# A change to a kernel

A Trainium2 kernel in Tile. Each change is traced through the code before it is run; then its result is given, and at the end why.

## The inputs

From the reference program:

~~~python
D_MODEL = 1024
BATCH = 1
SEQ = 512
DEPTH = 2
CTX_LEN = 256
GRID_W = 64
N_MIXERS = 4
MLP_HIDDEN = 4 * D_MODEL
N_MOD = 6
NORM_EPS = 1e-6
NEG_INF = -1e30
ATTN_HEADS = 16
ATTN_KV_HEADS = 4
ATTN_GROUP = ATTN_HEADS // ATTN_KV_HEADS
HEAD_DIM = D_MODEL // ATTN_HEADS
WINDOW = 128
ATTN_BLOCK = 128
ROPE_BASE = 10000.0
ROPE_AXIS_DIM = HEAD_DIM // 2
ROPE_FREQS = ROPE_AXIS_DIM // 2
GLA_HEADS = 4
GLA_KEY_DIM = D_MODEL // 2
GLA_VAL_DIM = D_MODEL
GLA_DK = GLA_KEY_DIM // GLA_HEADS
GLA_DV = GLA_VAL_DIM // GLA_HEADS
GLA_GATE_RANK = 16
GLA_TAU = 16.0
SCAN_CHUNK = 64
RWKV_HEAD_SIZE = 64
RWKV_HEADS = D_MODEL // RWKV_HEAD_SIZE
RWKV_DECAY_RANK = 64
RWKV_AAA_RANK = 64
RWKV_GATE_RANK = 128
RWKV_LN_EPS = 64e-5
L2_EPS = 1e-12
HGRN_EXPAND = 128
HGRN_HEADS = D_MODEL // HGRN_EXPAND
HGRN_FORGET_DIM = HGRN_HEADS * HGRN_EXPAND
HGRN_IN_DIM = D_MODEL // HGRN_HEADS
N_ATTN_LAYERS = (DEPTH + 3) // N_MIXERS
N_GLA_LAYERS = (DEPTH + 2) // N_MIXERS
DEPTH_2 = 1
CHUNK = 64
def setup_inputs(seed=0):
    out = dict(first_inputs(seed))
    for name, value in second_inputs(seed + 1).items():
        if name != "x":
            out[name + "_2"] = value
    return out
def setup_inputs(seed=0):
    import zlib
    import numpy as np
    out = dict(_drawn_inputs(seed))
    spreads = {}
    factors = {'g_post_mix': 3.098,
     'g_pre_mlp': 3.933,
     'g_post_mlp': 3.417,
     'attn_sink': 8.0,
     'gla_g_norm': 5.267,
     'mix_norm_gain_2': 5.508,
     'b_gate_2': 8.0,
     'q_gain_2': 8.0,
     'k_gain_2': 8.0,
     'rel_bias_2': 7.785,
     'ssm_lambda_re_2': 188.592,
     'ssm_lambda_im_2': 10.226,
     'ssm_log_step_2': 3.302,
     'ssm_b_re_2': 23.326,
     'ssm_b_im_2': 21.641,
     'ssm_c_re_2': 23.464,
     'ssm_c_im_2': 23.508,
     'b_glu_2': 36.629,
     'group_bias_2': 64.0,
     'expert_bias_2': 64.0,
     'ffn_norm_gain_2': 8.0}
    for name, (base, spread) in spreads.items():
        noise = np.random.default_rng([zlib.crc32(name.encode()), seed]).standard_normal(out[name].shape)
        drawn = base * np.exp(spread * noise) if base else spread * noise
        out[name] = jnp.asarray(drawn.astype(out[name].dtype))
    for name, factor in factors.items():
        out[name] = (out[name] * factor).astype(out[name].dtype)
    return out
~~~

## The kernel

This version passes the check below. Parts that the changes do not touch are left out, as marked.

~~~python
import math
from contextlib import ExitStack
import numpy as np
import concourse.bass as bass
import concourse.tile as tile
from concourse import mybir
from concourse.masks import make_identity
F32 = mybir.dt.float32
F32R = mybir.dt.float32r
BF = mybir.dt.bfloat16
I32 = mybir.dt.int32
U32 = mybir.dt.uint32
AF = mybir.ActivationFunctionType
ALU = mybir.AluOpType
AX = mybir.AxisListType
SP = mybir.EngineType.SP
P = 128
D = 1024
KC = 8
L = 512
NCTX = 256
NEG = -1e30
EPS = 1e-6
def _unit_in(w, c=256):
    k, n = w.shape
    return np.ascontiguousarray(
        w.reshape(k // P, P, n // c, c).transpose(2, 1, 0, 3).reshape(n // c, P, -1))
def _unit_out(w):
    k, n = w.shape
    return np.ascontiguousarray(
        w.reshape(k // 256, 2, P, n).transpose(0, 2, 1, 3).reshape(k // 256, P, -1))
def _cols(v):
    return np.ascontiguousarray(v.reshape(-1, P).T)
# ... lines 34 to 47 left out
    def __init__(self):
        self.parts, self.at, self.n = [], {}, 0
    def add(self, name, a):
        a = np.ascontiguousarray(a, np.float32).reshape(P, -1)
        self.at[name] = (self.n, a.shape[1])
        self.parts.append(a)
        self.n += a.shape[1]
    def array(self):
        return np.concatenate(self.parts, axis=1)
# ... lines 57 to 125 left out
class Kern:
    def __init__(self, tc, A, at):
        self.tc, self.nc, self.A, self.at = tc, tc.nc, A, at
        self.stack = ExitStack()
        e = self.stack.enter_context
        self.c = e(tc.tile_pool(name="const", bufs=1))
        self.w = e(tc.tile_pool(name="wstream", bufs=2))
        self.s = None
        self.t = e(tc.tile_pool(name="tiny", bufs=6))
        self.dram = e(tc.tile_pool(name="dram", bufs=1, space=bass.MemoryType.DRAM))
        self.p2 = e(tc.tile_pool(name="ps2", bufs=2, space=bass.MemoryType.PSUM))
        self.p1 = e(tc.tile_pool(name="ps1", bufs=4, space=bass.MemoryType.PSUM))
        nc = self.nc
        self.small = self.c.tile([P, A["small"].shape[1]], F32, name="small")
        nc.sync.dma_start(self.small, A["small"])
        self.ident = self.c.tile([P, P], F32, name="ident")
        make_identity(nc, self.ident)
        self.identb = self.c.tile([P, P], BF, name="identb")
# ... lines 144 to 146 left out
        self.mhalf = self.c.tile([P, 4], F32, name="mhalf")
        nc.vector.memset(self.mhalf, -0.5)
    def right(self, name, bufs=1):
        return self.tc.tile_pool(name=name, bufs=bufs, side=self.sides["right"])
    def left(self, name, bufs=1):
        return self.tc.tile_pool(name=name, bufs=bufs, side=self.sides["left"])
    def opened(self, pool):
        st = ExitStack()
        return st.enter_context(pool), st
    def scratch(self, side="right"):
        st = ExitStack()
        self.s = st.enter_context(self.tc.tile_pool(name="scratch", bufs=1, side=side))
        return st
    def residual(self, ctx):
        lat = self.stack.enter_context(self.left("xl"))
        return [(lat if i < 4 else ctx).tile([P, D], F32, name=self.nm("x")) for i in range(6)]
    def sm(self, name):
        a, n = self.at[name]
        return self.small[:, a:a + n]
    def nm(self, s):
        self.n += 1
        return f"{s}_{self.n}"
    def raw(self, ap, tag="raw"):
        r = self.w.tile([P, 2048], F32, tag=tag, name=self.nm("raw"))
        self.nc.sync.dma_start(r, ap)
        return r
    def unit(self, ap, r=None):
        r = self.raw(ap) if r is None else r
        hi = self.w.tile([P, 2048], F32R, tag="whi", name=self.nm("whi"))
        lo = self.w.tile([P, 2048], F32R, tag="wlo", name=self.nm("wlo"))
        self.nc.scalar.copy(hi, r)
        self.nc.vector.tensor_sub(lo, r, hi.bitcast(F32))
        return hi, lo
    def bank(self):
        return self.p1.tile([P, 512], F32, tag="b", name=self.nm("b"))
    def bank2(self):
        return self.p2.tile([P, 1024], F32, tag="b2", name=self.nm("b2"))
    def tiny(self, n, dt=F32):
        return self.t.tile([P, n], dt, tag=f"t{n}", name=self.nm("t"))
    def mm3(self, out, ah, al, bh, bl, start, stop):
        mm = self.nc.tensor.matmul
        mm(out, ah, bh, start=start, stop=False)
        mm(out, ah, bl, start=False, stop=False)
        mm(out, al, bh, start=False, stop=stop)
    def mm3s(self, outs, ah, al, bhs, bls, start, stop):
        mm = self.nc.tensor.matmul
        for o, b in zip(outs, bhs):
            mm(o, ah, b, start=start, stop=False)
        for o, b in zip(outs, bls):
            mm(o, ah, b, start=False, stop=False)
        for o, b in zip(outs, bhs):
            mm(o, al, b, start=False, stop=stop)
# ... lines 199 to 207 left out
        for _ in range(3):
# ... lines 209 to 212 left out
    def sumsq(self, x, n=D):
        ss = self.tiny(1)
        junk = self.s.tile([P, D], BF, tag="junk", name=self.nm("junk"))
        self.nc.scalar.activation(junk[:, :n], x, AF.Square, accum_out=ss)
        return ss
    def prenorm(self, x, scale, shift, h, col, wide=True):
# ... lines 219 to 221 left out
        xn = self.s.tile([P, D], F32, tag="xn", name=self.nm("xn"))
        nc.vector.tensor_scalar(xn, x, r, None, op0=ALU.mult)
        f = self.s.tile([P, KC, P], F32, tag="h", name=self.nm("h"))
# ... lines 225 to 239 left out
    def postnorm(self, x, y, gate):
        nc = self.nc
        ss2 = self.tiny(2)
        for n, b in enumerate(y):
            junk = self.s.tile([P, D], BF, tag="junk", name=self.nm("junk"))
# ... lines 245 to 248 left out
        for n, b in enumerate(y):
            d = slice(n * 512, n * 512 + 512)
            t = self.s.tile([P, 512], F32, tag="pn", name=self.nm("pn"), bufs=2)
            nc.vector.scalar_tensor_tensor(t, b, r, gate[:, d], op0=ALU.mult, op1=ALU.mult)
            nc.vector.tensor_add(x[:, d], x[:, d], t)
    def mod_init(self):
        nc = self.nc
        self.csil = self.c.tile([P, KC, 32], F32, name="csil")
        nc.vector.memset(self.csil, 0.0)
        nc.scalar.activation(self.csil[:, :, 0:2], self.sm("c").rearrange("p (k b) -> p k b", b=2), AF.Silu)
        self.modT = [self.c.tile([P, 48, 2], F32, name=f"modT{l}") for l in range(2)]
        self.aff = {}
    def mod_half(self, pool, l, m, half, tag="rows", raws=("raw", "raw"), own=None):
        nc = self.nc
        b = self.bank()
        for u in range(2):
            w = self.A[f"w_mod{l}"][4 * m + 2 * half + u]
            if own:
                r = own.tile([P, 2048], F32, tag="mraw", name=self.nm("raw"), bufs=4)
# ... lines 268 to 276 left out
        rows = pool.tile([P, 4, P], F32, tag=tag, name=self.nm("rows"), bufs=1)
# ... lines 278 to 287 left out
    def mod_affine(self, l, which, ks=slice(0, KC)):
        nc = self.nc
        m0 = 0 if which == "mix" else 3
        if (l, which) not in self.aff:
            self.aff[l, which] = [self.c.tile([P, 2, KC], F32, name=self.nm("aff")) for _ in range(2)]
        sc, sh = self.aff[l, which]
        gp = self.sm(f"g_pre_{which}{l}")
        at = lambda m: slice(8 * m + ks.start, 8 * m + ks.stop)
# ... lines 296 to 300 left out
    def mod_gate(self, l, which, b, pool):
        nc = self.nc
        m = 2 if which == "mix" else 5
        v = self.tiny(KC)
        nc.vector.tensor_mul(v, self.modT[l][:, 8 * m:8 * m + 8, b], self.sm(f"g_post_{which}{l}"))
        out = pool.tile([P, D], F32, tag=f"gate{b}", name=self.nm("gate"))
        ps = self.bank2()
        for k in range(KC):
            nc.tensor.matmul(ps[:, k * P:k * P + P], v[:, k:k + 1].to_broadcast([P, P]), self.ident,
                             start=True, stop=True)
        nc.scalar.copy(out, ps)
        return out
    def inproj(self, hs, unit, m, outs, kcs=KC):
        wh, wl = unit
        n = wh.shape[1] // kcs
        for kc in range(kcs):
            c = slice(kc * n + m * P, kc * n + m * P + P)
            self.mm3s(outs, wh[:, c], wl[:, c], [h[0][:, kc, :] for h in hs], [h[1][:, kc, :] for h in hs],
                      kc == 0, kc == kcs - 1)
    def natproj(self, h, t, unit, out, kcs=KC):
        wh, wl = unit
        n = wh.shape[1] // kcs
        d = slice(t * P, t * P + P)
        for kc in range(kcs):
            c = slice(kc * n, kc * n + n)
            self.mm3(out, h[0][:, kc, d], h[1][:, kc, d], wh[:, c], wl[:, c], kc == 0, kc == kcs - 1)
    def pair(self, pool, tag, shape):
        return tuple(pool.tile(shape, F32R, tag=tag + x, name=self.nm(tag)) for x in "hl")
def first_norm(K, h):
    nc, A = K.nc, K.A
    hi, lo = h
    K.mod_init()
    with K.left("start") as sp, K.scratch():
        xT = sp.tile([P, KC, NCTX + L], F32, name="xT")
        xs = []
        for i in range(6):
            xs.append(sp.tile([P, D], F32, tag="xi", name=K.nm("x"), bufs=6))
            nc.sync.dma_start(xs[i], A["ctx"][i] if i < 2 else A["x"][i - 2])
        def turned(i, x):
            r = K.rsqrt(K.sumsq(x), 1, D)
            nc.vector.tensor_scalar(x, x, r, None, op0=ALU.mult)
            b = K.bank2().rearrange("p (k t) -> p k t", k=KC)
            for kc in range(KC):
                nc.tensor.transpose(b[:, kc, :], x[:, kc * P:(kc + 1) * P], K.ident)
            nc.scalar.copy(xT[:, :, i * P:i * P + P], b)
        def affine(kc):
            f = xT[:, kc, :]
            nc.vector.tensor_scalar(f[:, :NCTX], f[:, :NCTX], sc[:, 1, kc:kc + 1], sh[:, 1, kc:kc + 1],
                                    op0=ALU.mult, op1=ALU.add)
            nc.scalar.activation(f[:, NCTX:], f[:, NCTX:], AF.Identity, scale=sc[:, 0, kc:kc + 1],
                                 bias=sh[:, 0, kc:kc + 1])
            nc.scalar.copy(hi[:, kc, :], f)
            nc.vector.tensor_sub(lo[:, kc, :], f, hi[:, kc, :].bitcast(F32))
# ... lines 354 to 366 left out
def layer0_attn(K):
    tc, nc, A = K.tc, K.nc, K.A
    st = ExitStack()
    rp = st.enter_context(K.right("rope"))
    rope = rp.tile([P, 2, L], F32, name="rope")
# ... lines 372 to 377 left out
    with ExitStack() as left:
        qp = left.enter_context(tc.tile_pool(name="qkv", bufs=1))
        Q = [qp.tile([P, NCTX + L], F32R, name=K.nm("Q")) for _ in range(16)]
        KH = [qp.tile([P, NCTX + L], F32R, name=K.nm("KH")) for _ in range(4)]
        KL = [qp.tile([P, NCTX + L], F32R, name=K.nm("KL")) for _ in range(4)]
        V = qp.tile([P, 6, 256], F32, name="v")
        mask = qp.tile([P, 2, P], BF, name="mask")
# ... lines 385 to 389 left out
        sk = qp.tile([P, 3, 16], BF, name="sk")
        sr = qp.tile([P, 16], F32, name="sr")
        sink3 = qp.tile([3, 16], BF, name="sink3")
        one3 = qp.tile([3, P], BF, name="one3")
# ... lines 394 to 401 left out
        with st:
            swap = [(i + 16) % 32 for i in range(32)]
            def qk_chunk(u, m, isq):
                b = K.bank2()
                K.inproj([hc, hl], u, m, [b[:, 0:NCTX], b[:, 512:1024]])
                s = 0.125 if isq else 1.0
                r = rp.tile([P, NCTX + L], F32, tag="r", name=K.nm("r"), bufs=2)
                t = rp.tile([P, L], F32, tag="rt", name=K.nm("rt"), bufs=2)
                nc.scalar.activation(r[:, :NCTX], b[:, :NCTX], AF.Copy, scale=s)
                nc.vector.stream_shuffle(t, b[:, 512:], swap)
                nc.vector.tensor_mul(t, t, rope[:, 1, :])
                nc.vector.scalar_tensor_tensor(r[:, NCTX:], b[:, 512:], s, rope[:, 0, :], op0=ALU.mult, op1=ALU.mult)
                nc.vector.scalar_tensor_tensor(r[:, NCTX:], t, s, r[:, NCTX:], op0=ALU.mult, op1=ALU.add)
                return r
# ... lines 416 to 437 left out
        K.ctx_pool, K.ctx_close = K.opened(K.right("xc"))
        K.opool = ExitStack()
        op = K.opool.enter_context(K.right("oT"))
        oc = op.tile([P, KC, NCTX], F32, name="oTc")
        ol = op.tile([P, KC, L], F32, name="oTl")
        mods = [(0, m, x) for m in (2, 3, 4, 5) for x in range(2)]
        mods += [(1, m, x) for m in (1, 0) for x in range(2)]
        with K.right("att", 2) as ap:
            def scores(qb, j):
# ... lines 447 to 455 left out
                if lat and j % 2 == 0:
                    three = K.w.tile([P, 2048], F32, tag="wlo", name=K.nm("p3"))[:, :1926]
                    three = three.rearrange("p (g n) -> p g n", g=3)
                for g in range(4):
                    h = 4 * j + g
                    S = K.bank2()
# ... lines 462 to 475 left out
                    elif lat or g % 2 == 0:
                        p = ap.tile([P, 642], F32, tag="p", name=K.nm("p"), bufs=10)
# ... lines 478 to 483 left out
                    yield
                done.append((qb, j, pr, den, [2 + w for w in range(w0, w1 + 1)] + [0, 1]))
            def values(*two):
                qb, j, _, _, tiles = two[0]
                nt = len(tiles)
                for _, _, _, den, _ in two:
                    nc.vector.reciprocal(den, den)
                O = K.bank()
                for c, kt in enumerate(tiles):
                    if c % 2 == 0:
                        n_t[0] += n_t[0] > 0
                        if n_t[0] % 3:
                            w = K.w.tile([P, 2048], F32, tag="whi", name=K.nm("pt"))
                        else:
                            w = ap.tile([P, 2048], F32, tag="pt", name=K.nm("pt"), bufs=1)
                    ts = []
                    for i, (_, _, pr, _, _) in enumerate(two):
                        T = K.bank()
                        for g in range(4):
                            nc.tensor.transpose(T[:, g * P:g * P + P], pr[g][:, c * P:c * P + P], K.ident)
                        x = (c % 2 * 2 + i) * 512
                        ts.append(w[:, x:x + 512])
                        if i:
                            nc.vector.tensor_copy(ts[i], T)
# ... lines 508 to 518 left out
                R = K.bank()
# ... lines 520 to 548 left out
def out_full(K, w_units, tiles, finish, side="right", pre=(), cut=KC - 1, loaded=None):
    nc = K.nc
    with K.tc.tile_pool(name="wres", bufs=1, side=K.sides[side]) as wp:
        def split(i, o, t):
            oh = wp.tile([P, KC, P], F32R, tag="oh", name=K.nm("oh"), bufs=2)
            ol = wp.tile([P, KC, P], F32R, tag="ol", name=K.nm("ol"), bufs=2)
            for kcs, x in o if isinstance(o, list) else [(slice(0, KC), o)]:
                nc.scalar.copy(oh[:, kcs], x[:, :, t * P:t * P + P])
                nc.vector.tensor_sub(ol[:, kcs], x[:, :, t * P:t * P + P], oh[:, kcs].bitcast(F32))
            return oh, ol
        us = [pre[u] if pre else K.unit(w_units[u]) for u in range(2)]
        now = split(*tiles[0])
        for u in range(2, 4):
            r = K.raw(w_units[u])
            hi, lo = (wp.tile([P, 2048], F32R, name=K.nm("wr")) for _ in range(2))
            nc.scalar.copy(hi, r)
            nc.vector.tensor_sub(lo, r, hi.bitcast(F32))
            us.append((hi, lo))
        us = [[x.rearrange("p (a b) -> p a b", a=2) for x in u] for u in us]
        if loaded:
            loaded()
        last = None
        for x, (i, _, _) in enumerate(tiles):
            oh, ol = now
            bs = [K.bank(), K.bank()]
            for kc in range(KC):
                wh, wl = us[kc // 2]
                n = [slice(0, 512), slice(512, 1024)]
                K.mm3s(bs, oh[:, kc, :], ol[:, kc, :], [wh[:, kc % 2, x] for x in n],
                       [wl[:, kc % 2, x] for x in n], kc == 0, kc == KC - 1)
                if kc == 0 and x + 1 < len(tiles):
                    now = split(*tiles[x + 1])
                if last and kc == cut:
# ... lines 582 to 584 left out
def mlp(K, l, hs, nts, finish, swap, side, split=False, filler=None):
    tc, nc, A = K.tc, K.nc, K.A
    NB = 16
    ntile = sum(nts)
    where = [(g, t) for g, n in enumerate(nts) for t in range(n)]
    with tc.tile_pool(name="mlp", bufs=1, side=side) as mp, tc.tile_pool(name="mlph", bufs=4, side=side) as hp:
        acc = [mp.tile([P, D], F32, name=K.nm("acc")) for _ in range(ntile)]
        hid = {}
        def first(b):
            u = K.unit(A[f"w_mlp_in{l}"][b])
            hid[b] = []
            for m in range(2):
# ... lines 597 to 604 left out
                for g, c, n, out in parts:
                    hh, hl = (x[:, c:c + n] for x in pairs[g])
                    f = hp.tile([P, nts[g] * P], F32, tag=f"hf{g}", name=K.nm("hf"), bufs=1)[:, :n]
# ... lines 608 to 610 left out
                    nc.vector.tensor_sub(hl, f, hh.bitcast(F32))
                hid[b].append(pairs)
        def second(blocks):
            us = [K.unit(A[f"w_mlp_out{l}"][b]) for b in blocks]
            ks = [(b, m) for b in blocks for m in range(2)]
            for i, (g, t) in enumerate(where):
                d = slice(t * P, t * P + P)
                bs = [K.bank(), K.bank()]
                for x, (b, m) in enumerate(ks):
# ... lines 620 to 622 left out
                    K.mm3s(bs, hh[:, d], hl[:, d], [wh[:, x] for x in n], [wl[:, x] for x in n],
                           x == 0, x == len(ks) - 1)
                for n in range(2):
                    a = acc[i][:, n * 512:n * 512 + 512]
                    if blocks[0] == 0:
                        nc.scalar.copy(a, bs[n])
                    else:
                        nc.vector.tensor_add(a, a, bs[n])
                if blocks[-1] == NB - 1 and i:
                    finish(i - 1, [acc[i - 1][:, :512], acc[i - 1][:, 512:]])
            if blocks[-1] == NB - 1:
                finish(i, [acc[i][:, :512], acc[i][:, 512:]])
        for b in range(NB):
            first(b)
            if 0 < b < NB - 1:
                second([b - 1])
            if filler and b == 1:
                z = hp.tile([P, nts[0] * P], F32, tag="hf0", name=K.nm("hf"), bufs=1)
# ... lines 641 to 644 left out
        swap()
        second([NB - 2, NB - 1])
def layer0(K):
    A = K.A
    oc, ol, w_o = layer0_attn(K)
    X = K.residual(K.ctx_pool)
# ... lines 651 to 655 left out
    pre = lambda i, sc, sh, wide=True: K.prenorm(X[i], sc[:, i // 4], sh[:, i // 4], h[i // 4], i % 4 * P, wide)
    with K.scratch(), K.right("gate") as gp:
        gates = []
        def finish(i, bs):
            if not gates:
                gates.extend(K.mod_gate(0, "mix", b, gp) for b in range(2))
            K.postnorm(X[i], bs, gates[i // 4])
            if i < 4:
                pre(i, sc, sh)
        def loads():
            for i, x in enumerate(X):
                K.nc.sync.dma_start(x, A["x"][i] if i < 4 else A["ctx"][i - 4])
        out_full(K, A["w_o0"], [(i, ol, i) for i in range(4)] + [(4 + i, oc, i) for i in range(2)], finish,
                 pre=w_o, loaded=loads)
    K.opool.close()
    h[1] = K.pair(h_close.enter_context(K.left("h1c")), "hc", [P, KC, NCTX])
    with K.scratch(), K.right("gate") as gp:
        for i in (4, 5):
            pre(i, sc, sh, False)
        gates2 = []
        def swap():
            gates2.extend(K.mod_gate(0, "mlp", b, gp) for b in range(2))
            h_close.close()
            hp, K.h_close = K.opened(K.left("h2l"))
            hcp, K.hc_close = K.opened(K.left("h2c"))
            h[:] = [K.pair(hp, "hl", [P, KC, L]), K.pair(hcp, "hc", [P, KC, NCTX])]
        def finish2(i, y):
            K.postnorm(X[i], y, gates2[i // 4])
            pre(i, sc1, sh1)
        mlp(K, 0, list(h), [4, 2], finish2, swap, "right")
    K.ctx_close.close()
    return X[:4], h
def layer1_mix(K, hl, hc):
    tc, nc, A = K.tc, K.nc, K.A
    v, a, mm = nc.vector, nc.scalar, nc.tensor.matmul
    s = 1.0 / 16.0
    K.opool = ExitStack()
    qk = K.opool.enter_context(K.right("glaqk"))
    zq = qk.tile([P, 4, L], F32, name="zq")
    zk = qk.tile([P, 4, NCTX + L], F32, name="zk")
    st = ExitStack()
    zp = st.enter_context(K.right("gla"))
    zv = zp.tile([P, 6, D], F32, name="zv")
    zd = zp.tile([P, NCTX + L], F32R, name="zd")
    wu = zp.tile([P, 2, 512], F32R, name="wu")
    def v_unit(c):
        u = K.unit(A["gla_in"][4 + c])
        d = slice(c * 256, c * 256 + 256)
        for t in (2, 3, 4, 5, 0, 1):
            b = K.bank()
            K.natproj(hc if t < 2 else hl, t if t < 2 else t - 2, u, b[:, :256])
            a.copy(zv[:, t, d], b[:, :256])
    with K.right("glaw") as wp:
        v_unit(0)
        v_unit(1)
        wf = wp.tile([P, 2, 512], F32, name="wu_f")
        wh = wp.tile([P, 2, 512], F32R, name="wu_h")
        nc.scalar.dma_start(wf, A["gla_up"])
        less = wp.tile([P, 1], F32, name="less")
# ... lines 715 to 723 left out
        wd = [wp.tile([P, KC, 96], t, name=K.nm("wd")) for t in (F32, F32R, F32R)]
# ... lines 725 to 750 left out
    K.hc_close.close()
    pp = st.enter_context(K.right("glap", 2))
    og = pp.tile([P, 4, D], F32, name="og", bufs=1)
    gn = pp.tile([P, 256], F32, name="gla_gn", bufs=1)
    nc.scalar.dma_start(gn, A["gla_gn"][None, :].to_broadcast([P, 256]))
    ones = pp.tile([P, NCTX], F32, name="ones", bufs=1)
    v.memset(ones, 1.0)
    reset = pp.tile([P, L], F32, name="reset", bufs=1)
# ... lines 759 to 761 left out
    def gate_unit(c, u):
        d = slice(c * 256, c * 256 + 256)
        for t in range(4):
            b = K.bank()
            K.natproj(hl, t, u, b[:, :256])
            v.tensor_copy(og[:, t, d], b[:, :256])
    def decays(h):
        out = []
        for d in range(2):
# ... lines 771 to 775 left out
            e = pp.tile([P, NCTX + L], F32, tag="e", name=K.nm("e"), bufs=1)
            g = e
            cu = pp.tile([P, NCTX + L], F32, tag="cu", name=K.nm("cu"), bufs=1)
# ... lines 779 to 784 left out
            m3 = pp.tile([P, 3, 4], F32, tag=f"m3{d}", name=K.nm("m3"), bufs=4)
# ... lines 786 to 798 left out
            q = pp.tile([P, L], F32, tag=f"q{d}", name=K.nm("qd"), bufs=4 - 3 * d)
            k = pp.tile([P, NCTX + L], F32, tag=f"k{d}", name=K.nm("ki"), bufs=4 - 3 * d)
# ... lines 801 to 806 left out
            v.tensor_mul(ko, k, zk[:, h, :])
            out.append((qo, ko, m3))
        return out
    def states(h, dec):
# ... lines 811 to 815 left out
        kc_ = hp.tile([P, 4, P], F32, tag="ktc", name=K.nm("ktc"), bufs=1)
        a.copy(kc_, chunks(b))
        kt = []
        for d in range(2):
            lo, e_lm = (0, 2) if d == 0 else (1, 0)
            ke = hp.tile([P, 3, P], F32, tag=f"ke{d}", name=K.nm("ke"), bufs=1)
# ... lines 822 to 826 left out
            x = hp.tile([P, 3, P], F32, tag=f"kt{d}", name=K.nm("ktl"), bufs=1)
            a.copy(x, chunks(b)[:, :3])
            kt.append((lo, x))
        AT = hp.tile([P, 4, P], F32, tag="AT", name=K.nm("AT"))
        Af, Ab = K.bank(), K.bank()
# ... lines 832 to 843 left out
        S = hp.tile([P, 2, 256], F32, tag="S0", name=K.nm("S"))
        a.copy(S, b.rearrange("p (d x) -> p d x", d=2))
        S = [S[:, 0], S[:, 1]]
        ST = [[None] * 4, [None] * 4]
        for n in range(4):
            if n < 3:
                b = K.bank()
            for d in range(2):
                c = n if d == 0 else 3 - n
                ST[d][c] = S[d]
                if n < 3:
                    mm(half(b, d), kt[d][1][:, c - kt[d][0]], zv[:, 2 + c, vs], start=True, stop=True)
                    S2 = hp.tile([P, 256], F32, tag=f"S{d}{n}", name=K.nm("S"))
# ... lines 857 to 859 left out
        for d in range(2):
            x = chunks(dec[d][0])
            v.tensor_mul(x, x, dec[d][2][:, 2 * d, :, None].to_broadcast([P, 4, P]))
            qs.append(x)
        return AT, ST, qs
    def output(h, AT, ST, qs):
        O = K.bank2()
        ss = K.tiny(4)
        vs = slice(h * 256, h * 256 + 256)
        for c in range(4):
# ... lines 870 to 873 left out
            junk = hp.tile([P, 256], BF, tag="jk", name=K.nm("jk"))
# ... lines 875 to 877 left out
        for c in range(4):
            y = hp.tile([P, 256], F32, tag="y", name=K.nm("y"), bufs=4)
            v.scalar_tensor_tensor(y, O[:, c * 256:c * 256 + 256], r[:, c:c + 1], og[:, c, vs],
                                   op0=ALU.mult, op1=ALU.mult)
            ys.append(y)
        return h, ys
    def turn(h, ys):
        for t, dst in ((0, zq[:, h, :]), (1, zk[:, h, NCTX:])):
            b = K.bank()
            for c in range(4):
                nc.tensor.transpose(b[:, c * P:c * P + P], ys[c][:, t * P:t * P + P], K.ident)
            a.copy(dst, b)
# ... lines 890 to 906 left out
    K.h_close.close()
    hp = st.enter_context(K.right("glah", 2))
    dbl = hp.tile([P, P], F32, name="dbl", bufs=1)
    v.tensor_scalar(dbl, K.ident, 1.0, None, op0=ALU.add)
    upper = hp.tile([P, P], F32, name="upper", bufs=1)
# ... lines 912 to 914 left out
    upi = hp.tile([P, P], I32, name="upi", bufs=1)
    v.tensor_copy(upi, upper)
    S, Y = {}, {}
    for h in range(6):
# ... lines 919 to 927 left out
        for i in range((2, 2, 1, 1, 1, 1)[h]):
            K.mod_half(hp, *mods.pop(0), tag="ktc", raws=(("whi", "wlo"), ("raw", "raw"))[i])
        if 1 <= h < 5:
            Y[h - 1] = output(h - 1, *S[h - 1])
# ... lines 932 to 937 left out
def layer1(K, X, h, ssm):
# ... lines 939 to 941 left out
    h3 = K.pair(hp, "hl", [P, KC, L])
    with K.scratch(), K.right("gate") as gp:
        gates = []
        def finish(i, bs):
            if not gates:
                gates.append(K.mod_gate(1, "mix", 0, gp))
            K.postnorm(X[i], bs, gates[0])
            K.prenorm(X[i], sc[:, 0], sh[:, 0], h3, i * P)
        out_full(K, K.A["w_o1"], [(i, oT, i) for i in range(4)], finish)
    K.opool.close()
    h = []
    with K.scratch(), K.right("gate") as gp:
        gates2 = []
        def swap():
            gates2.append(K.mod_gate(1, "mlp", 0, gp))
            t_close.close()
            h_close.close()
            hp, K.h_close = K.opened(K.left("h4"))
            h.extend(K.pair(hp, "hl", [P, KC, L]))
        def finish2(i, y):
            K.postnorm(X[i], y, gates2[0])
            K.prenorm(X[i], K.sm("mix_gain"), None, h, i * P)
        tp, t_close = K.opened(K.left("ssmt"))
        mlp(K, 1, [h3], [4], finish2, swap, "right", True, ssm.constants(tp))
    return h
class SSM:
    def __init__(self, K):
        self.K = K
        self.w1 = K.dram.tile([P, 2, 16, P], F32, name="ssm_w1")
        self.g = K.dram.tile([P, 2, 16, P], F32, name="ssm_g")
        self.k = K.dram.tile([16, 32, 15, 16], F32, name="ssm_k")
        self.a8 = K.c.tile([P, 2, 2, 16], F32, name="ssm_a8")
    def constants(self, tp):
        K = self.K
        nc, v, a = K.nc, K.nc.vector, K.nc.scalar
        tn = lambda *s: tp.tile([P] + list(s), F32, name=K.nm("st"), bufs=1)
# ... lines 978 to 982 left out
        B = tp.tile([P, 2, 16, 16], F32, name="ssm_b", bufs=1)
        C = tp.tile([P, 2, 16, 16], F32, name="ssm_c", bufs=1)
# ... lines 985 to 987 left out
        ki = tp.tile([P, 16], I32, name="ssm_ki", bufs=1)
        PR, PI = tn(9, 16), tn(9, 16)
# ... lines 990 to 997 left out
        def wrap(z):
            for cmp, s in ((ALU.is_gt, 1.0), (ALU.is_lt, -1.0)):
                v.tensor_scalar(t, z, s * math.pi, -s * 2 * math.pi, op0=cmp, op1=ALU.mult)
                add(z, z, t)
            v.tensor_scalar(z, z, 3.1415925, -3.1415925, op0=ALU.min, op1=ALU.max)
# ... lines 1003 to 1050 left out
        QR, QI = tn(8, 16), tn(8, 16)
# ... lines 1052 to 1058 left out
        W = w[:, :, 0:8]
        for part in range(2):
            F = tp.tile([P, 16, 8, 16], F32, tag="ssm_F", name=K.nm("F"), bufs=1)
# ... lines 1062 to 1066 left out
            for q in range(4):
# ... lines 1068 to 1070 left out
                f = tp.tile([P, 4, P], F32, tag="ssm_w", name=K.nm("w1"), bufs=2)
# ... lines 1072 to 1075 left out
        G = tn(2, 16, 9, 16)
# ... lines 1077 to 1090 left out
        bd = tp.tile([P, 2, 16, 32], F32, tag="ssm_F", name="ssm_bd", bufs=1)
# ... lines 1092 to 1102 left out
        kk = tp.tile([P, 4, P], F32, tag="ssm_w", name="ssm_kk", bufs=2)
        a.copy(kk, b.rearrange("p (q x) -> p q x", q=4))
        same = tn(16)
# ... lines 1106 to 1116 left out
    def inputs(self, zp, sp, u_rows):
        K = self.K
        nc, v, a = K.nc, K.nc.vector, K.nc.scalar
        ur = u_rows.rearrange("(j t) f -> j t f", t=8)
        UT = self.UT = zp.tile([P, 32, 64], F32, name="ssm_ut")
        Z = self.Z = zp.tile([P, 65, 2, 16], F32, name="ssm_z")
        v.memset(Z[:, 0], 0.0)
        for q in range(4):
            U = sp.tile([64, 8, P], F32, tag="ssm_u", name=K.nm("U"), bufs=1)
            nc.gpsimd.dma_start(U, ur[:, :, q * P:q * P + P])
            Ug = sp.tile([64, 8, 8, 16], F32, tag="ssm_ug", name=K.nm("Ug"), bufs=1)
# ... lines 1128 to 1132 left out
        for q in range(2):
            for part in range(2):
                w = sp.tile([P, 8, P], F32, tag="ssm_w1", name=K.nm("w1"), bufs=2)
# ... lines 1136 to 1142 left out
    def states(self, zp):
        v, Z = self.K.nc.vector, self.Z
        for j in range(1, 63):
            w = zp.tile([P, 2, 2, 16], F32, tag="ssm_t", name=self.K.nm("t"), bufs=2)
            v.tensor_mul(w, Z[:, j, :, None, :].to_broadcast([P, 2, 2, 16]), self.a8)
            v.tensor_add(Z[:, j + 1], Z[:, j + 1], w[:, 0])
            v.tensor_add(Z[:, j + 1], Z[:, j + 1], w[:, 1])
    def load(self, sp):
        nc = self.K.nc
        self.G = sp.tile([P, 2, 16, 2, P], F32, name="ssm_g2", bufs=1)
        self.W3 = sp.tile([P, 32, P], F32, name="ssm_w3", bufs=1)
        for part in range(2):
            for g in range(2):
                s = slice(64 * g, 64 * g + 64)
                nc.gpsimd.memset(self.G[s, part, :, 1 - g], 0.0)
                nc.sync.dma_start(self.G[s, part, :, g], self.g[s, part])
        for t in range(8):
            nc.sync.dma_start(self.W3[16 * t:16 * t + 16].rearrange("p g (t c) -> p g t c", t=8),
                              self.k[:, :, 7 - t:15 - t, :])
    def outputs(self, sp, Q, zT):
        K, Z, UT, G, W3 = self.K, self.Z, self.UT, self.G, self.W3
# ... lines 1164 to 1175 left out
        Y = sp.tile([P, 8, P], F32, tag="ssm_y", name=K.nm("Y"))
# ... lines 1177 to 1183 left out
def block2_mix(K, X, hl, ssm, out):
    tc, nc, A = K.tc, K.nc, K.A
    v = nc.vector
    u_d = K.dram.tile([512, 512], F32, name="u_rows")
    W = A["w_in2"]
    g_d = K.dram.tile([16, P, L], F32, name="gates_d")
    lo_, hi_ = slice(0, 64), slice(64, 128)
    with ExitStack() as left:
        yp = left.enter_context(K.left("b2y"))
        ya = K.pair(yp, "ya", [P, 4, L])
        zT = yp.tile([P, 4, L], F32, name="zT")
        sz, sz_close = K.opened(K.left("b2s"))
        zp, z_close = K.opened(K.left("b2"))
        qT = zp.tile([P, 4, L], F32, name="qT2")
        kT = zp.tile([P, 4, L], F32, name="kT2")
        V = zp.tile([P, 4, 512], F32, name="v2")
        with K.right("b2t", 2) as pp, K.right("b2i") as ip:
            qg = pp.tile([P, 64], F32, name="qg", bufs=1)
            v.tensor_scalar(qg, K.sm("q_gain"), 0.125, None, op0=ALU.mult)
            def u_unit(c):
                w = K.unit(W[c])
                for t in range(4):
                    b = K.bank()
                    K.natproj(hl, t, w, b[:, :256])
                    u = pp.tile([P, 256], F32, tag="u", name=K.nm("u"))
                    nc.scalar.copy(u, b[:, :256])
                    nc.gpsimd.dma_start(u_d[t * P:t * P + P, (c - 6) * 256:(c - 5) * 256], u)
            def qk_unit(c):
                w = K.unit(W[c])
                raw = pp.tile([P, 4, 4, 64], F32, tag="qr", name=K.nm("qr"))
                ss = K.tiny(16)
                for t in range(4):
# ... lines 1216 to 1219 left out
                    sq = pp.tile([P, 4, 64], F32, tag="sq", name=K.nm("sq"))
# ... lines 1221 to 1223 left out
            def qk_norm(c, raw, ss):
                r = K.rsqrt(ss, 16, 64)
                r3 = raw.rearrange("p t h d -> p (t h) d")
                v.tensor_mul(r3, r3, r[:, :, None].to_broadcast([P, 16, 64]))
                gn = qg if c < 2 else K.sm("k_gain")
                v.tensor_mul(r3, r3, gn[:, None, :].to_broadcast([P, 16, 64]))
                b = K.bank2().rearrange("p (m t) -> p m t", m=2)
                for m in range(2):
                    for t in range(4):
                        nc.tensor.transpose(b[:, m, t * P:t * P + P],
                                            raw[:, t, 2 * m:2 * m + 2].rearrange("p h d -> p (h d)"), K.ident)
                nc.scalar.copy((qT if c < 2 else kT)[:, 2 * (c % 2):2 * (c % 2) + 2, :], b)
            def v_unit(c):
                w = K.unit(W[c])
                d = slice((c - 4) * 256, (c - 3) * 256)
                for t in range(4):
                    b = K.bank()
                    K.natproj(hl, t, w, b[:, :256])
                    nc.scalar.copy(V[:, t, d], b[:, :256])
# ... lines 1243 to 1258 left out
        def gate_unit(c):
            w = K.unit(W[8 + c])
            for m in range(2):
                b = K.bank()
                K.inproj([hl], w, m, [b])
                gt = gpool.tile([P, L], F32, tag="g", name=K.nm("g"))
                nc.scalar.copy(gt, b)
                nc.gpsimd.dma_start(g_d[2 * c + m], gt)
                yield
        with K.right("at2", 2) as ap:
            def scores(h):
                TB = ap.tile([P, 512], F32, tag="tb", name=K.nm("tb"))
                nc.sync.dma_start(TB, A["rel"][h])
                nc.gpsimd.memset(TB[0:64, 448:512], NEG)
                s, o = (lo_, hi_) if h % 2 == 0 else (hi_, lo_)
                Q, KH, KL = (ap.tile([P, L], F32R, tag=x, name=K.nm(x), bufs=1) for x in ("Q2", "KH2", "KL2"))
# ... lines 1275 to 1282 left out
                for qt in range(4):
# ... lines 1284 to 1286 left out
                    S = Sb[:, qt % 2 * 512:qt % 2 * 512 + 512]
# ... lines 1288 to 1290 left out
                    sc = ap.tile([P, L], F32, tag="s", name=K.nm("s"))
# ... lines 1292 to 1295 left out
                    p = ap.tile([P, n], F32, tag=f"p{qt}", name=K.nm("p"), bufs=3)
                    nc.scalar.activation(p, sc[:, :n], AF.Exp, bias=nm, accum_out=den[:, qt:qt + 1])
                    pr.append(p)
                    yield
                done.append((h, pr, den))
            def values(*two):
                for h, pr, den in two:
# ... lines 1303 to 1305 left out
                O = K.bank()
                for kt in range(4):
                    d = slice(kt * P, 512)
                    pt = ap.tile([P, 2, 512], F32, tag="pt", name=K.nm("pt"))
                    for i, (h, pr, _) in enumerate(two):
                        T = K.bank()
# ... lines 1312 to 1325 left out
            def gates(c0, c1):
                for c in range(c0, c1):
                    yield from gate_unit(c)
# ... lines 1329 to 1346 left out
        K.opool = ExitStack()
        op = K.opool.enter_context(K.right("mT"))
        mT = op.tile([P, KC, L], F32, name="mT")
        gs = left.enter_context(K.right("gload", 4))
        def branch(w, y, m, f, row):
            b = K.bank()
            K.inproj([y], w, m, [b], kcs=4)
            g = gs.tile([P, L], F32, tag="g", name=K.nm("g"))
            nc.sync.dma_start(g, g_d[row])
            nc.scalar.activation(g, g, AF.Sigmoid, bias=bg[:, row:row + 1])
            return b, g
# ... lines 1358 to 1366 left out
        sz_close.close()
        ys = K.pair(left.enter_context(K.left("b2o")), "ys", [P, 4, L])
        with K.left("ssmz", 2) as sp:
            z = K.pair(sp, "z", [P, 4, L])
# ... lines 1371 to 1373 left out
            for f in range(4):
                b = K.bank()
                K.inproj([z], wg, f, [b], kcs=4)
                g = sp.tile([P, L], F32, tag="gl", name=K.nm("gl"))
# ... lines 1378 to 1389 left out
    def fin(i, bs):
        for n in range(2):
            d = slice(n * 512, n * 512 + 512)
            v.tensor_add(X[i][:, d], X[i][:, d], bs[n])
        if i == 0:
            for n in range(moe.NA):
                moe.fetch(n // 3, n % 3)
        moe.row(X[i], i)
# ... lines 1398 to 1400 left out
class Moe:
    CAP = 128
    EXTRA, MOST = 3, 7
    def __init__(self, K, out):
        self.K, self.out = K, out
        nc, v, gp = K.nc, K.nc.vector, K.nc.gpsimd
        CAP, MOST = self.CAP, self.MOST
        self.st = ExitStack()
        self.mp = self.st.enter_context(K.left("moe"))
        self.wp = self.st.enter_context(K.left("moew"))
        self.xp = self.st.enter_context(K.left("moex", 2))
        self.h_d = K.dram.tile([L, D], F32, name="h_rows")
        self.more = None
        one = self.one
        self.slots = one("slots", [P, P], BF)
        gp.iota(self.slots, pattern=[[1, P]], base=0, channel_multiplier=0, allow_small_or_imprecise_dtypes=True)
# ... lines 1417 to 1427 left out
        self.before = one("before", [P, P], BF)
        gp.memset(self.before, 1.0)
        gp.affine_select(self.before, self.before, pattern=[[1, P]], compare_op=ALU.is_gt, fill=0.0, base=0,
                         channel_multiplier=-1)
# ... lines 1432 to 1441 left out
        self.raws = {}
        self.n = self.nhi = 0
    NA, NB = 5, 5
    def one(self, name, shape, dt=F32):
        return self.mp.tile(shape, dt, name=name)
    def fetch(self, e, u, src=None, after=None):
        i = self.n % (self.NA + self.NB + 2)
        pool, bufs = (self.wp, self.NA) if i < self.NA else (self.K.w, 2) if i < self.NA + 2 else (self.more, self.NB)
        r = pool.tile([P, 2048], F32, tag="raw", name=self.K.nm("raw"), bufs=bufs)
        if after is not None:
            self.K.nc.vector.tensor_copy(r[:, 0:1], after)
        self.K.nc.sync.dma_start(r, self.K.A["w_e"][e, u] if src is None else src)
        self.raws[e, u] = r
        self.n += 1
    def row(self, x, t):
        K = self.K
        nc, v = K.nc, K.nc.vector
        d = slice(t * P, t * P + P)
        xT = self.xp.tile([P, KC, P], F32R, tag="xl", name=K.nm("xT")).bitcast(F32)
        b = K.bank2().rearrange("p (k t) -> p k t", k=KC)
        for k in range(KC):
            nc.tensor.transpose(b[:, k, :], x[:, k * P:k * P + P], K.ident)
        nc.scalar.copy(xT, b)
        ss = K.tiny(1)
        junk = self.xp.tile([P, D], BF, tag="junk", name=K.nm("junk"), bufs=1)
        nc.scalar.activation(junk, x, AF.Square, accum_out=ss)
        r = K.rsqrt(ss, 1, D)
        b = K.bank()
        for k in range(KC):
            nc.tensor.matmul(b[:, :20], xT[:, k, :], self.wr[:, k, :], start=k == 0, stop=k == KC - 1)
        v.scalar_tensor_tensor(self.lg[:, t, :], b[:, :20], r, K.sm("r_bias"), op0=ALU.mult, op1=ALU.add)
        h = self.xp.tile([P, KC, P], F32R, tag="xh", name=K.nm("h")).bitcast(F32).rearrange("p k t -> p (k t)")
        v.scalar_tensor_tensor(h, x, r, self.gain, op0=ALU.mult, op1=ALU.mult)
        nc.gpsimd.dma_start(self.h_d[d, :], h)
        nc.gpsimd.dma_start(self.out[d, :], x)
        self.last_h = h
    def route(self):
        K, one = self.K, self.one
        nc, v, a = K.nc, K.nc.vector, K.nc.scalar
        CAP, MOST = self.CAP, self.MOST
# ... lines 1482 to 1484 left out
        def softmax_num(x, e):
            v.tensor_reduce(m4, x, axis=AX.X, op=ALU.max)
            v.tensor_sub(e, x, bc(m4))
            a.activation(e, e, AF.Exp)
        def first_max(x, oh):
            v.tensor_reduce(m4, x, axis=AX.X, op=ALU.max)
            v.tensor_tensor(oh, x, bc(m4), op=ALU.is_equal)
            v.tensor_mul(oh, oh, self.pref[:, None, :].to_broadcast([P, 4, 4]))
            v.tensor_reduce(s4, oh, axis=AX.X, op=ALU.max)
            v.tensor_tensor(oh, oh, bc(s4), op=ALU.is_equal)
# ... lines 1495 to 1512 left out
        E = E4.rearrange("p x t e -> p (x t) e")
# ... lines 1514 to 1532 left out
        def placed(name, at, which, n, values):
# ... lines 1534 to 1537 left out
            for i, (parts, out, add) in enumerate(values):
                m = one(f"{name}{i}", [P, len(parts), 8, n], BF)
                for j, q in enumerate(parts):
                    v.tensor_mul(m[:, j], which, q[:, :, None].to_broadcast([P, 8, n]))
                d = o[:, i * n:i * n + n]
                for k in range(8):
                    for j in range(len(parts)):
                        nc.tensor.matmul(d, oh[:, k, :], m[:, j, k, :], start=k + j == 0, stop=k + j == 6 + len(parts))
                v.tensor_scalar(out, d, add, None, op0=ALU.add)
                yield
        N = 16 + MOST
        self.tab, self.wts = one("tab", [P, N], I32), one("wts", [P, N])
        w3 = one("w3", [P, 3, 8], BF)
        ids = [self.ids[:, j] for j in range(2)], self.tab, float(L)
        ws = [w3[:, j] for j in range(3)], self.wts, 0.0
        main = placed("oh", rank, E, 16, [(p, o[:, :16], a) for p, o, a in (ids, ws)])
# ... lines 1554 to 1599 left out
        yield from placed("ohx", q, which, MOST, [(p, o[:, 16:], a) for p, o, a in (ids, ws)])
    def gather(self, s, xe):
        at = bass.IndirectOffsetOnAxis(ap=self.tab[:, s:s + 1], axis=0)
        self.K.nc.gpsimd.indirect_dma_start(out=xe, out_offset=None, in_=self.h_d, in_offset=at, bounds_check=L - 1,
                                            oob_is_err=False)
        return xe, at
    def rows_in(self, pool, xe):
        K = self.K
        nc = K.nc
        x = K.pair(self.xp, "x", [P, KC, P])
        b = K.bank2().rearrange("p (k t) -> p k t", k=KC)
        for k in range(KC):
            nc.tensor.transpose(b[:, k, :], xe[:, k * P:k * P + P], K.ident)
        nc.scalar.copy(x[0], b)
        nc.vector.tensor_sub(x[1], b, x[0].bitcast(F32))
        return x
    def split(self, r):
        K = self.K
        pool = self.more if self.nhi % 3 == 2 else K.w
        self.nhi += 1
        hi, lo = (pool.tile([P, 2048], F32R, tag=t, name=K.nm(t)) for t in ("whi", "wlo"))
        K.nc.scalar.copy(hi, r)
        K.nc.vector.tensor_sub(lo, r, hi.bitcast(F32))
        return hi, lo
    def hidden(self, pool, x, unit, w, between=None):
        K = self.K
        b = K.bank()
        for k in range(KC):
            if k % 4 == 0:
                wh, wl = unit(k // 4)
            if k == 4 and between:
                between()
            c = slice((k % 4) * 512, (k % 4) * 512 + 512)
            K.mm3(b, x[0][:, k, :], x[1][:, k, :], wh[:, c], wl[:, c], k == 0, k == KC - 1)
        g = pool.tile([P, 256], F32, tag="g", name=K.nm("g"))
        K.nc.scalar.activation(g, b[:, :256], AF.Silu)
        K.nc.vector.scalar_tensor_tensor(g, g, w, b[:, 256:], op0=ALU.mult, op1=ALU.mult)
        return g
    def turn(self, pool, g):
        K = self.K
        b = K.bank()
        for k in range(2):
            K.nc.tensor.transpose(b[:, k * P:k * P + P], g[:, k * P:k * P + P], K.ident)
        gg = K.pair(pool, "g", [P, 2, P])
        bv = b[:, :256].rearrange("p (k t) -> p k t", k=2)
        K.nc.scalar.copy(gg[0], bv)
        K.nc.vector.tensor_sub(gg[1], bv, gg[0].bitcast(F32))
        return gg
    def down(self, g, unit, y, at):
        K = self.K
        b = K.bank2()
        bs = [b[:, :512], b[:, 512:]]
        wh, wl = unit(2)
        for k in range(2):
            n = [slice(k * D, k * D + 512), slice(k * D + 512, k * D + D)]
            K.mm3s(bs, g[0][:, k, :], g[1][:, k, :], [wh[:, x] for x in n], [wl[:, x] for x in n], k == 0, k == 1)
        K.nc.scalar.copy(y, b)
        K.nc.gpsimd.indirect_dma_start(out=self.out, out_offset=at, in_=y, in_offset=None, compute_op=ALU.add,
                                       bounds_check=L - 1, oob_is_err=False)
    def finish(self, X):
        K = self.K
        nc, tc, A = K.nc, K.tc, K.A
        EXTRA, MOST = self.EXTRA, self.MOST
        N = 16 + EXTRA
        mo = ExitStack()
        self.more = mo.enter_context(K.right("moer"))
        pool = mo.enter_context(K.right("moep", 2))
        XE = X[:2] + [self.xp.tile([P, KC, P], F32R, tag="xl", name=K.nm("xe")).bitcast(F32).rearrange("p k t -> p (k t)")]
        Y = X[2:]
        A3 = len(XE)
        r = self.route()
        n0, n1, n2 = self.NA + 2, self.NA + 5, self.NA + self.NB + 2
        for i in range(self.NA, n1):
            self.fetch(i // 3, i % 3, after=self.last_h[:, 0:1] if i >= n0 else None)
        next(r)
        for x in XE:
            nc.gpsimd.memset(x, 0.0)
        tab = {s: self.gather(s, XE[s]) for s in range(A3)}
        for _ in r:
            pass
        regs = {}
        for i in range(self.n, 3 * N):
            e, u = i // 3, i % 3
            src = None
            if e >= 16:
                if e not in regs:
                    regs[e] = nc.values_load(self.xe_i[0:1, e - 16:e - 15], engines=(SP,), min_val=0, max_val=15)
                src = A["w_e"][bass.ds(regs[e], 1), u].rearrange("o p x -> (o p) x")
            self.fetch(e, u, src, XE[0][:, 0:1] if i < n2 else None)
        unit = lambda e: lambda u: self.split(self.raws[e, u])
        x = {0: self.rows_in(pool, tab[0][0])}
        g = {}
        for e in range(N + 1):
            if e < N:
                if e + A3 < N:
                    tab[e + A3] = self.gather(e + A3, XE[e % A3])
                def rows():
                    x[e + 1] = self.rows_in(pool, tab[e + 1][0])
                g[e] = self.hidden(pool, x[e], unit(e), self.wts[:, e:e + 1], rows if e + 1 < N else None)
            if e:
                self.down(g[e - 1], unit(e - 1), Y[e % 2], tab[e - 1][1])
# ... lines 1701 to 1703 left out
        with tc.If(n_x > EXTRA):
            for s in range(EXTRA, MOST):
                e = nc.values_load(self.xe_i[0:1, s:s + 1], engines=(SP,), min_val=0, max_val=15)
                src = A["w_e"][bass.ds(e, 1)]
                unit = lambda u: K.unit(src[:, u].rearrange("o p x -> (o p) x"))
                t = self.gather(16 + s, XE[0])
                w = self.wts[:, 16 + s:17 + s]
                g = self.turn(pool, self.hidden(pool, self.rows_in(pool, t[0]), unit, w))
                self.down(g, unit, Y[0], t[1])
        mo.close()
        self.st.close()
def program(tc, A, at, out):
    K = Kern(tc, A, at)
    X, h = layer0(K)
    ssm = SSM(K)
    h = layer1(K, X, h, ssm)
    K.sides = {"left": "right", "right": "left"}
    block2_mix(K, X, h, ssm, out).finish(X)
    K.stack.close()
def kernel(**inputs):
    import concourse.bacc as _bacc
    from concourse.bass_utils import run_bass_kernel_spmd as _run
    laid, at = prep(inputs)
    nc = _bacc.Bacc("TRN2", target_bir_lowering=False, num_devices=1)
    arrays, A = {}, {}
    for name, a in laid.items():
        a = np.ascontiguousarray(a)
        arrays[f"in_{name}_dram"] = a
        A[name] = nc.dram_tensor(f"in_{name}_dram", a.shape, mybir.dt.from_np(a.dtype), kind="ExternalInput").ap()
    out = nc.dram_tensor("out_0_dram", (L, D), F32, kind="ExternalOutput").ap()
# ... lines 1734 to 1738 left out
~~~

## The check

Each version is built for the chip and then run in the instruction-level simulator with its race detector on. The run must end, and the outputs must be finite and agree with the reference within bounds. A version can fail by a data race, a semaphore race, a deadlock, NaN or inf, wrong values, a read of memory that it has not written, or a refusal by the build. The simulator fills memory that was never written with NaN and refuses most reads of bytes that still belong to an earlier tile. Tile gives a tile its slot at its first write; tiles of one tag take their slots in the order in which the code first writes them, while other ready work may be reordered; a deadlock over slots is found when the kernel is built. The race detector takes semaphore waits and drains, with what follows from them, as order. Queue order serves between TensorE's matmuls and transposes, except in the row-tile case below; on another engine it does not order a compute instruction's write after an earlier compute instruction's read, whatever the distance. It also counts as data races, when nothing orders them, two engines on one PSUM bank and 32-partition quadrant, reads included; two matmuls from different row tiles of one tiling mode into one bank and quadrant; and two Pool instructions in which different Q7 cores both read or both write the same 16 partitions, the cores being counted from each operand's start partition. A wait on an engine's compute instruction covers its earlier compute instructions. Most reads of SBUF or PSUM bytes last written under another tensor's name are refused, padding included.

## Change 1, to the kernel above

~~~diff
--- before.py
+++ after.py
@@ -1664,13 +1664,14 @@
         mo = ExitStack()
         self.more = mo.enter_context(K.right("moer"))
         pool = mo.enter_context(K.right("moep", 2))
-        XE = X[:2] + [self.xp.tile([P, KC, P], F32R, tag="xl", name=K.nm("xe")).bitcast(F32).rearrange("p k t -> p (k t)")]
-        Y = X[2:]
-        A3 = len(XE)
         r = self.route()
         n0, n1, n2 = self.NA + 2, self.NA + 5, self.NA + self.NB + 2
         for i in range(self.NA, n1):
             self.fetch(i // 3, i % 3, after=self.last_h[:, 0:1] if i >= n0 else None)
+        B = X[:4] + [self.xp.tile([P, KC, P], F32R, tag=t, name=K.nm("xy")).bitcast(F32).rearrange("p k t -> p (k t)")
+                     for t in ("xl", "xl", "xh")]
+        XE, Y = B[:4], B[4:]
+        A3 = len(XE)
         next(r)
         for x in XE:
             nc.gpsimd.memset(x, 0.0)
@@ -1697,7 +1698,7 @@
                     x[e + 1] = self.rows_in(pool, tab[e + 1][0])
                 g[e] = self.hidden(pool, x[e], unit(e), self.wts[:, e:e + 1], rows if e + 1 < N else None)
             if e:
-                self.down(g[e - 1], unit(e - 1), Y[e % 2], tab[e - 1][1])
+                self.down(g[e - 1], unit(e - 1), Y[e % len(Y)], tab[e - 1][1])
             if e < N:
                 g[e] = self.turn(pool, g[e])
         n_x = nc.values_load(self.xe_i[0:1, MOST:MOST + 1], min_val=0, max_val=MOST)
~~~

### Trace

1. The diff, in order.
- Hunk 1a removes `XE = X[:2] + [xl tile]`, `Y = X[2:]` and the old `A3` (2 + 1 = 3).
- Hunk 1b, after the fetch loop, builds `B` from `X[:4]` plus three tiles of `self.xp`, tags `xl`, `xl`, `xh`. Now `XE = B[:4]` (the four X tiles), `Y = B[4:]` (three xp tiles), `A3 = 4`.
- Hunk 2 changes the index of `Y` from `e % 2` to `e % len(Y)`, that is `e % 3`.

2. Shapes and count of X. `layer0` returns `X[:4]`, each `[P, D]` F32, so `B` has 7 entries. The xp tiles are `[P, KC, P]` F32R, bitcast and flattened to `[P, 1024]` F32, the shape which `gather` and `down` need. `K.nc.scalar.copy(y, b)` takes a 1024-wide PSUM source into SBUF, which ScalarE can do. Operands are legal.

3. Does moving the lines behind the fetches matter? The fetches read `self.last_h[:, 0:1]` for i = 7..9, the `xh` tile of row 3. The new `xh` tile gets its slot only at its first write, in `down`, and the release of `last_h` depends on all its readers. No stale read arises there.

4. Gather rotation. `tab = {s: self.gather(s, XE[s]) for s in range(A3)}` fills X[0..3] for s = 0..3 after `memset(x, 0.0)` on each. At e = 0, `e + A3` = 4 goes to `XE[0]`, whose reader `rows_in(pool, tab[0][0])` was written earlier; at e = 14, expert 18 goes to `XE[2]`, after `x[14]` was built from it in trip 13. Tile orders the write behind those reads. The older readers of X[2] and X[3] (the DMA to `self.out` in `row`, the square, the transposes) are tracked accesses of the same tiles. This closes.

5. Y rotation: Y[1] at e = 1, Y[2] at e = 2, Y[0] at e = 3, repeating to e = 19 (N = 16 + 3), plus `Y[0]` again inside `tc.If(n_x > EXTRA)`. Each is fully written by the copy before its scatter reads it. So contents are sound; slots remain to be checked.

6. Who else uses tags `xl` and `xh` in `self.xp`? The pool is `K.left("moex", 2)`, two slots per tag. `row` uses `xl` and `xh`, finished by then. `rows_in` calls `K.pair(self.xp, "x", [P, KC, P])`, and `pair` forms `tag=tag + x ... for x in "hl"`: exactly `xh` and `xl`. So every `x[e]` needs one slot of each tag, shared with Y.

7. Old accounting: one `xl` slot held by the XE tile throughout, one left for `rows_in`; both `xh` slots free. New accounting: Y[0] and Y[1] are both `xl`, Y[2] is `xh`. Is anything left of `xl`?

8. Trips by hand, `xl` only.
- Before the loop: x[0] takes slot a.
- e = 0: `rows()` makes x[1], slot b.
- e = 1: x[2] takes a, after hidden(0) has released x[0]. Then `down(g[0], ..., Y[1], ...)` first writes Y[1]; it takes b, after hidden(1).
- e = 2: x[3] waits for hidden(2) to release a. Y[2] is `xh`, and takes x[2]'s slot there, leaving one for the pairs.
- e = 3: x[4] takes a, after hidden(3). Then Y[0]'s first write needs an `xl` slot: b is held by Y[1], a by x[4] until hidden(4).
- e = 4: `rows()` makes x[5], whose `xl` comes after Y[0] in the tag's order. If Y[0] does get a, both slots are in Y's hands.

9. Can a Y tile be released in time? Y[1] is written again at e = 4, 7, ..., 19, and Y[0] at e = 6, ..., 18 and in the If. A slot is freed only after all accessors. Y[1]'s write at e = 7 is `down(g[6], ...)`, which needs hidden(6), which needs x[6], which needs an `xl` slot after x[5]. Thus x[5] waits for Y[1] or Y[0], and both wait for x[5] or later. That is a cycle, independent of data and of engine timing.

10. Could reordering avoid it? First writes within a tag follow code order, so x[5] cannot overtake Y[0]; and even if it did, Y[0] would then hold the last slot while later pairs still need one up to x[18]. Reordering does not help. `xh` alone would work: Y[2] holds one and the pairs cycle through the other.

11. Remaining places: the partly omitted `finish` lines (`n_x` guard) and `route` do not alter these tags as printed, and are not needed. The If also calls `rows_in` with Y[0] still live, the same shortage again.

12. Weighing: no earlier race or illegal operand was found. The certain fault is the exhaustion of tag `xl` (two slots, two long-lived Y tiles, plus a pair per expert). The forecast is a slot deadlock found while the kernel is built, around x[5] at trip e = 4.

Verdict before the run: it deadlocks (chance of passing: 3 in 100).

### Result

The version deadlocked.

~~~text
DeadlockException: Deadlock detected!
Tile raw_2841_17692 (needed by I-17693, InstDMACopy from kernel.py::1453) is waiting for a slot of tag 'raw' of pool 'wstream' (bufs=2); all of that tag's slots are held by raw_2829_17668, raw_2830_17670.
Tile whi_2960_18254 (needed by I-18256, InstTensorCopy from kernel.py::1621) is waiting for a slot of tag 'whi' of pool 'moer' (bufs=1); all of that tag's slots are held by whi_2945_18174.
Tile raw_2843_17696 (needed by I-17697, InstDMACopy from kernel.py::1453) is waiting for a slot of tag 'raw' of pool 'moer' (bufs=5); all of that tag's slots are held by raw_2831_17672, raw_2832_17674, raw_2833_17676, raw_2834_17678, raw_2835_17680.
Tile x_2935_18115 (needed by I-18126, InstTensorTensor from kernel.py::1614) is waiting for a slot of tag 'xl' of pool 'moex' (bufs=2); all of that tag's slots are held by xy_2816_17419, xy_2817_17420.
Tile x_2949_18194 (needed by I-18205, InstTensorCopy from kernel.py::1613) is waiting for a slot of tag 'xh' of pool 'moex' (bufs=2); all of that tag's slots are held by x_2934_18114, xy_2818_17421.
Tile whi_2962_18270 (needed by I-18272, InstTensorCopy from kernel.py::1621) is waiting for a slot of tag 'whi' of pool 'wstream' (bufs=2); all of that tag's slots are held by whi_2947_18190, whi_2954_18223.
Tile b2_2953_18222 (needed by I-18227, InstMatmult from kernel.py::194) is waiting for a slot of tag 'b2' of pool 'ps2' (bufs=2); all of that tag's slots are held by b2_2936_18116, b2_2951_18196.
Tile raw_2848_17706 (needed by I-17707, InstDMACopy from kernel.py::1453) is waiting for a slot of tag 'raw' of pool 'moew' (bufs=5); all of that tag's slots are held by raw_2836_17682, raw_2837_17684, raw_2838_17686, raw_2839_17688, raw_2840_17690.
If the tiles on a line above must be live at the same time, raise bufs= for their tag or give some of them another tag.
  line 1735, in kernel: with tile.TileContext(nc, schedule_with_timeline_sim=True) as tc:
~~~

## Trying a fix

Steps 8 and 9 found it: `xy_2816` and `xy_2817`, two entries of `Y`, hold both `xl` slots of `moex`, so the pair's `x_2935` starves; `xy_2818` takes only one `xh` slot. Each tag must leave one slot to `rows_in`; `self.gain` can replace one `xl` tile.

~~~diff
--- before.py
+++ after.py
@@ -1670,5 +1670,5 @@
             self.fetch(i // 3, i % 3, after=self.last_h[:, 0:1] if i >= n0 else None)
         B = X[:4] + [self.xp.tile([P, KC, P], F32R, tag=t, name=K.nm("xy")).bitcast(F32).rearrange("p k t -> p (k t)")
-                     for t in ("xl", "xl", "xh")]
+                     for t in ("xl", "xh")] + [self.gain]
         XE, Y = B[:4], B[4:]
         A3 = len(XE)
~~~

`Y` then holds one `xl` slot, one `xh` slot and `self.gain`, whose last printed reader is `row`. The remaining slot of each tag passes from pair to pair once `hidden` ends, as `xl` did in the passing version. All four gather targets and three output tiles stay, with no added SBUF. The risk is `self.gain`'s left-out definition: it is likely a full-width F32 tile. Later readers in left-out lines seem unlikely. Chance of passing: 85 in 100.

The patched version passed the check.

The run confirms that one `xl` slot and one `xh` slot are enough for the pairs, and that `self.gain` can serve as an output tile, though its definition and later use were a guess at left-out lines. The patch cures the fault for the check and keeps four gather targets and three output tiles. It gives up only the gain's contents after `row`. The patched version was not run on a chip.

## Why change 1 failed

Tile frees a slot only after all accessors of its tile. Tiles of one tag are first written in code order, as the check states. A tag shared with a per-trip helper must therefore keep a slot that no long-lived tile holds.

In the passing kernel `Y = X[2:]` lay outside the pool, and the one `xe` tile took one `xl` slot, which left one for the pairs.

On a chip. The build stops while the instructions are being ordered, so no program exists and nothing reaches a chip.

The trace in hindsight. The forecast was right, and by the real cause. Steps 6 to 9 decided it.

Step 11 is false where it says "The If also calls `rows_in` with Y[0] still live, the same shortage again." `Y[1]` is last used at e = 19 and `Y[2]` at e = 17, so by then only `Y[0]` holds an `xl` slot. One stays free for each pair, and the shortage would not recur.

The deadlock bears out step 10 in that reordering gave no way out. Its claim that one long-lived tile in `xh` still lets the pairs cycle is borne out by the patched version, where `xl` and `xh` each hold one output tile.

To carry over. When a change gives buffers that are rewritten over a whole loop a tag that another helper also uses, expand the tags that helper builds and count the slots left for its per-trip tiles.
